# A change to a kernel

A Trainium2 kernel in raw Bass. Each change is traced through the code before it is run; then its result is given, and at the end why.

## The inputs

From the reference program:

~~~python
D_MODEL = 1024
BATCH = 1
SEQ = 256
DEPTH = 1
MEM_LEN = 256
POOL_WINDOWS = (2, 4, 8, 16)
POOL_GROUPS = 4
POOL_GROUP_DIM = D_MODEL // 8
POOL_DIM = POOL_GROUPS * POOL_GROUP_DIM
MLA_HEADS = 8
QK_NOPE_DIM = 128
QK_ROPE_DIM = 64
V_HEAD_DIM = 128
Q_LORA_RANK = 384
KV_LORA_RANK = 256
MLA_V_DIM = MLA_HEADS * V_HEAD_DIM
ROPE_THETA = 10000.0
Q_BLOCK = 128
XATTN_HEADS = 4
XATTN_HEAD_DIM = 128
XATTN_DIM = XATTN_HEADS * XATTN_HEAD_DIM
N_BRANCHES = 3
IN_SPLIT_SIZES = (POOL_DIM, Q_LORA_RANK, KV_LORA_RANK, QK_ROPE_DIM, XATTN_DIM, N_BRANCHES * D_MODEL)
D_IN = sum(IN_SPLIT_SIZES)
N_GROUPS = 4
EXPERTS_PER_GROUP = 8
N_EXPERTS = N_GROUPS * EXPERTS_PER_GROUP
TOP_K = 2
D_EXPERT = D_MODEL // 4
MOE_BLOCK = 128
RMS_EPS = 1e-6
NEG_INF = -1e30
N_HEADS = 16
HEAD_DIM = D_MODEL // N_HEADS
N_MIXERS = 2
CHUNK = 64
LEFT_CHUNKS = 8
BAND = (LEFT_CHUNKS + 1) * CHUNK
REL_CLIP = 128
N_REL = (CHUNK - 1) + REL_CLIP + 1
N_A_LAYERS = (DEPTH + N_MIXERS - 1) // N_MIXERS
def setup_inputs(seed=0):
    out = dict(first_inputs(seed))
    for name, value in second_inputs(seed + 1).items():
        if name != "x":
            out[name + "_2"] = value
    return out
def setup_inputs(seed=0):
    import zlib
    import numpy as np
    out = dict(_drawn_inputs(seed))
    spreads = {}
    factors = {'gate_b': 3.337,
     'mem_norm_g': 2.777,
     'b_router_group': 8.0,
     'b_router_expert': 2.71,
     'g_post_mix_2': 3.501,
     'g_pre_ffn_2': 3.595,
     'g_post_ffn_2': 4.84}
    for name, (base, spread) in spreads.items():
        noise = np.random.default_rng([zlib.crc32(name.encode()), seed]).standard_normal(out[name].shape)
        drawn = base * np.exp(spread * noise) if base else spread * noise
        out[name] = __import__('jax').numpy.asarray(drawn.astype(out[name].dtype))
    for name, factor in factors.items():
        out[name] = (out[name] * factor).astype(out[name].dtype)
    return out
~~~

## The kernel

This version passes the check below. Parts that the changes do not touch are left out, as marked.

~~~python
from contextlib import ExitStack
import numpy as np
import concourse.bass as bass
from concourse import mybir
F = mybir.dt.float32
FR = mybir.dt.float32r
I32 = mybir.dt.int32
ALU = mybir.AluOpType
ACT = mybir.ActivationFunctionType
AX = mybir.AxisListType.X
P = 128
RAW = 6
# ... lines 13 to 17 left out
EPS = 1e-6
# ... lines 19 to 24 left out
G_MIX, G_MEM, G_Q, G_KV, G_POOL, G_MIX2, G_FFN2, G_END = np.cumsum([0, 8, 8, 3, 2, 4, 8, 8]).tolist()
# ... lines 26 to 44 left out
class Queue:
    def __init__(self, sem, chained):
        self.sem, self.chained, self.items, self.n = sem, chained, [], 0
    def tok(self):
        return (self.sem, self.n)
    def __call__(self, fn, *waits, inc=1, free=False):
        waits = [w for w in waits if w is not None]
        if self.chained and not free and self.n:
            waits.append(self.tok())
        self.items.append((fn, waits, inc))
        self.n += inc
        return self.tok()
    def emit(self, eng):
        seen = {}
        for fn, waits, inc in self.items:
            need = {}
            for sem, val in waits:
                key = id(sem)
                if val > seen.get(key, 0) and val > need.get(key, (None, 0))[1]:
                    need[key] = (sem, val)
            for key, (sem, val) in need.items():
# ... lines 66 to 68 left out
            if inc:
                ins.then_inc(self.sem, inc)
class Banks:
    def __init__(self, tensors):
        self.t, self.free, self.order = tensors, [None] * len(tensors), list(range(len(tensors)))
# ... lines 74 to 76 left out
    def give(self, b, tok):
        self.free[b] = tok
        self.order.append(b)
def build(nc, x, mem, positions, w_in, gate_b, w_uq, w_uk, w_uv, pool_w, w_mem_kv, w_br_pool, w_br_mla,
          w_br_mem, w_out, w_gate_e, w_up_e, w_down_e, w_qkv, w_o, w_gate, w_up, w_down,
          gvec, grow, w_route, b_route, rel_ext, cst, cst_pool, out, force_general=False):
    ctx = ExitStack()
    with ctx:
        def sb(name, shape, dt=F):
            return ctx.enter_context(nc.sbuf_tensor(name, shape, dt))
# ... lines 87 to 93 left out
        def sp(fn, *waits):
            sp_items.append((fn, [w for w in waits if w is not None]))
        banks = Banks([ctx.enter_context(nc.psum_tensor(f"ps{i}", [P, 512], F)) for i in range(8)])
        def ps(b):
            return banks.t[b]
        raw = sb("raw", [P, RAW, 2048])
        with ExitStack() as rounded:
            wh, wl, fra, frb = (rounded.enter_context(nc.sbuf_tensor(n, s, FR)) for n, s in (
                ("wh", [P, PIECES, 1024]), ("wl", [P, PIECES, 1024]), ("fra", [P, 8192]), ("frb", [P, 4096])))
        ext = sb("ext", [P, EXT, 2048])
        hTh, hTl = (fra[:, a:a + 2048].rearrange("p (t n) -> p t n", t=8) for a in (0, 2048))
        mTh, mTl = (fra[:, a:a + 2048].rearrange("p (t n) -> p t n", t=8) for a in (4096, 6144))
        ymh, yml = (frb[:, a:a + 1024].rearrange("p (t n) -> p t n", t=4) for a in (0, 1024))
        yph, ypl = (frb[:, a:a + 1024].rearrange("p (t n) -> p t n", t=4) for a in (2048, 3072))
        X = sb("X", [P, 2, 1024])
        H = sb("H", [P, 2, 1024])
        junk = sb("junk", [P, 1024])
        C = sb("C", [P, C_END])
# ... lines 112 to 118 stand in the diff
        posi = sb("posi", [P, 2], I32)
        gb = sb("gb", [P, 2, 1024])
        rt = sb("rt", [P, 640])
        flag = sb("flag", [P, 1], I32)
        ident = C[:, C_ID:C_ID + P]
        def load(dst, src, *waits):
# ... lines 125 to 131 stand in the diff
        raw_count, raw_tok, slot_of = [0] * (RAW + EXT), {}, {}
        free_slots = [(i, None) for i in range(RAW)]
        units, pieces = [], []
        at = {"unit": 0, "piece": 0, "loaded": 0, "split": 0, "late": None, "late_sp": None, "experts": None}
        def unit(key, src, shape, split):
            units.append((key, src, shape, split))
            if split:
                per = max(1, 1024 // shape[1])
                for a in range(0, shape[0], per):
                    pieces.append((len(units) - 1, a, min(per, shape[0] - a)))
# ... lines 142 to 146 left out
        def issue():
            while at["loaded"] < len(units):
# ... lines 149 to 154 left out
                src = units[u][1]
                if u == at["late"]:
                    at["late_sp"] = len(sp_items)
                if len(src.shape) == 4:
                    parts = [(raw_view(u)[:, a, :].rearrange("p (b c) -> p b c", b=src.shape[2]), src[:, a])
                             for a in range(src.shape[1])]
                else:
                    parts = [(raw_view(u), src)]
                for dst, part in parts:
                    sp(lambda e, dst=dst, part=part, z=z: e.dma_start(dst, part).then_inc(s_raw[z], 16), tok)
# ... lines 165 to 211 left out
        def k8(w, c0, c1, key, split=True):
# ... lines 213 to 248 left out
        for c in (0, 2, 4, 1, 3, 5):
            k8(w_qkv[0], 512 * c, 512 * c + 512, ("qkv", c))
# ... lines 251 to 254 left out
        for c in range(12):
            if c < 11:
                for key, w in (("fg", w_gate), ("fu", w_up)):
                    unit((key, c), w[0].rearrange("(k p) n -> p k n", p=P)[:, :, 256 * c:256 * c + 256], (8, 256), True)
            if c:
# ... lines 260 to 266 stand in the diff
            for n, (a, b) in enumerate(pairs):
                last = n == len(pairs) - 1
                t = pe(lambda e, a=a, b=b, n=n, last=last: e.matmul(
# ... lines 270 to 276 stand in the diff
            if bs is None:
                bs = [banks.take() for _ in range(2)]
                first += [banks.free[b] for b in bs]
# ... lines 280 to 285 stand in the diff
                        for n, (a, w) in enumerate(((ah, h), (al, h), (ah, l))):
                            s0, s1 = k0 + kk == 0 and n == 0, k0 + kk == total - 1 and n == 2
                            end = s1 or (kk == k - 1 and i == 1 and n == 2)
                            tok = pe(lambda e, o=ps(bs[i])[:, 0:cols], a=a[:, k0 + kk, sl], w=w[:, kk, :],
                                     s0=s0, s1=s1: e.matmul(o, a, w, start=s0, stop=s1),
                                     t, *first, inc=1 if end else 0)
                            first = []
                done_piece(q, tok)
# ... lines 294 to 306 stand in the diff
                        for n, (a, w) in enumerate(((ah, h), (al, h), (ah, l))):
                            s0, s1 = k0 + kk == 0 and n == 0, k0 + kk == nk - 1 and n == 2
                            end = s1 or (kk == k - 1 and j == m - 1 and n == 2)
                            tok = pe(lambda e, o=ps(bs[j])[:, 0:256], a=a[:, k0 + kk, :], w=w[:, kk, sl],
                                     s0=s0, s1=s1: e.matmul(o, w, a, start=s0, stop=s1),
                                     t, *first, inc=1 if end else 0)
                            first = []
                done_piece(q, tok)
                k0 += k
                yield
            return bs, tok
        def whole(steps):
            while True:
                try:
                    next(steps)
                except StopIteration as end:
                    return end.value
        def beside(main, fill, n):
            for _ in main:
                for _ in range(n):
                    next(fill, None)
        def copy_out(o, b, src, *waits, eng=None):
            t = (eng or act)(lambda e: (e.copy if (eng or act) is act else e.tensor_copy)(o, src), *waits)
            banks.give(b, t)
            return t
        def split_out(oh, ol, b, src, *waits):
            t = act(lambda e: e.copy(oh, src), *waits)
            t = dve(lambda e: e.tensor_tensor(ol, src, oh.bitcast(F), ALU.subtract), t)
# ... lines 335 to 357 stand in the diff
                    b = banks.take()
# ... lines 359 to 397 stand in the diff
            for step in range(heads + 3):
                if step < heads:
                    b, t = scores(step)
                if 0 <= step - 2 < heads:
                    h = step - 2
                    parts, tn = norms.pop(h)
                    bt = banks.take()
                    for n, src in enumerate(parts):
                        t2 = pe(lambda e, bt=bt, n=n, src=src: e.transpose(ps(bt)[:, P * n:P * n + P], src, ident),
                                banks.free[bt], tn, inc=1 if n == len(parts) - 1 else 0)
                    s_free[h % 3] = t2
                    w = P * len(parts)
                    t3 = act(lambda e, bt=bt, h=h, w=w: e.copy(PT[h % 2][:, 0:w], ps(bt)[:, 0:w]), t2, pt_free[h % 2])
                    banks.give(bt, t3)
                    turned[h] = t3
                if step >= 3:
                    h = step - 3
                    tv = values(h, PT[h % 2], turned.pop(h))
                    pt_free[h % 2] = tv
                if step < heads:
                    view, mx, t = soften(step, b, t, S[step % 3], s_free[step % 3])
                    c = 4 * (step % 4)
                    for i in range(2):
                        t = act(lambda e, i=i, view=view, c=c, mx=mx: e.activation(
                            view[i][1], view[i][0], ACT.Exp, bias=mx[:, i:i + 1], scale=view[i][2],
                            accum_out=rt[:, c + i:c + i + 1]), t)
                    if view[0][3] is not None:
                        banks.give(view[0][3], t)
                    exps[step] = (view, c, t)
                if 0 <= step - 1 < heads:
                    h = step - 1
# ... lines 429 to 432 left out
                        tn = dve(lambda e, i=i, view=view, c=c: e.tensor_scalar(
                            view[i][1], view[i][1], rt[:, c + 2 + i:c + 3 + i], None, ALU.mult), t, free=True)
                    norms[h] = ([view[i][1][:, P * off:P * off + P] for i, off in view[2]], tn)
# ... lines 436 to 450 stand in the diff
        fr = [big[:, 8000:8064].rearrange("p (i c) -> p i c", i=2), big[:, 8064:8128].rearrange("p (i c) -> p i c", i=2)]
        posf = st[:, 92:94]
        dve(lambda e: e.tensor_copy(posf, posi[:, :]), d_pos)
        for i in range(2):
            dve(lambda e, i=i: e.tensor_scalar(fr[0][:, i, :], C[:, C_INVF:C_INVF + 32], posf[:, i:i + 1], None,
                                               ALU.mult), d_c)
        for f, shift in ((0, 0.25), (1, 0.0)):
            o = cs[:, f, :, :]
            dve(lambda e, shift=shift: e.tensor_scalar(fr[1], fr[0], float(1 / (2 * np.pi)), shift, ALU.mult, ALU.add))
            dve(lambda e: e.tensor_scalar(fr[1], fr[1], MAGIC, None, ALU.add))
            dve(lambda e: e.tensor_scalar(fr[1], fr[1], -MAGIC, None, ALU.add))
            for n, c in enumerate((TWO_PI_1, TWO_PI_2, TWO_PI_3)):
                src = fr[0] if n == 0 else o
                dve(lambda e, src=src, c=c, o=o: e.scalar_tensor_tensor(o, fr[1], -c, src, ALU.mult, ALU.add))
            if f == 0:
                dve(lambda e, o=o: e.tensor_scalar(o, o, float(np.pi / 2), None, ALU.add))
            dve(lambda e, o=o: e.tensor_scalar(o, o, PI_IN, -PI_IN, ALU.min, ALU.max))
        t_cs0 = dve.tok()
# ... lines 469 to 479 stand in the diff
        def x_scores(h):
            b = banks.take()
            for i in range(2):
# ... lines 483 to 485 left out
        def x_soften(h, b, t, s, sfree):
            mx = st[:, 80 + 2 * (h % 4):82 + 2 * (h % 4)]
# ... lines 488 to 501 left out
        cqT = big[:, 3072:3840].rearrange("p (t n) -> p t n", t=3)
        ckT = big[:, 3840:4352].rearrange("p (t n) -> p t n", t=2)
# ... lines 504 to 506 left out
        knT = big[:, 7936:9984].rearrange("p (t n) -> p t n", t=8)
        vv = H
        lat = big[:, 5888:6656].rearrange("p (i n) -> p i n", i=2)
        kr = big[:, 6656:6912].rearrange("p (i n) -> p i n", i=2)
        lat2 = big[:, 6912:7424].rearrange("p (i n) -> p i n", i=2)
        square = big[:, 7424:7936]
        L3 = [big[:, 8448 + 512 * z:8960 + 512 * z] for z in range(3)]
        toks = {}
        def latents():
            bs, t = yield from stream_tokens("qd", (hTh, hTl), 8, 384)
            rs, t = rstd([ps(b)[:, 0:384] for b in bs], 384, t, scratch=square)
            yield
            for i, b in enumerate(bs):
                t2 = dve(lambda e, i=i, b=b, rs=rs: e.tensor_scalar(lat[:, i, :], ps(b)[:, 0:384], rs[i], None,
# ... lines 521 to 527 stand in the diff
            yield
            for i, b in enumerate(bs):
                src = ps(b)
                dve(lambda e, i=i, src=src, rs=rs: e.tensor_scalar(lat2[:, i, :], src[:, 0:256], rs[i], None,
                                                                   ALU.mult), t, t_cs)
                x1, x2 = src[:, 256:288], src[:, 288:320]
                ct, sn = cosb[:, i, :], sinb[:, i, :]
                tm = L3[2][:, 128 * i:128 * i + 128]
# ... lines 536 to 538 left out
                t2 = dve(lambda e, x1=x1, sn=sn, tm=tm: e.tensor_tensor(tm[:, 96:128], x1, sn, ALU.mult), free=True)
                banks.give(b, t2)
                for z in (0, 64):
                    dve(lambda e, i=i, tm=tm, z=z: e.tensor_tensor(kr[:, i, z:z + 32], tm[:, 0:32], tm[:, 32:64],
                                                                   ALU.subtract), t2, free=True)
# ... lines 544 to 550 stand in the diff
                       inc=i)
            dve(lambda e: e.memset(krT[0][64:128, :], 0.0))
            dve(lambda e: e.memset(krT[1][0:64, :], 0.0))
            dve(lambda e, b=b: e.tensor_copy(krT[0][0:64, :], ps(b)[0:64, 0:256]), t)
            toks["kr"] = dve(lambda e, b=b: e.tensor_copy(krT[1][64:128, :], ps(b)[64:128, 0:256]), t)
            banks.give(b, toks["kr"])
            t_ck = act.tok()
            yield
            u, w, tw = next_raw("uqr")
            for i in range(2):
                b = banks.take()
                t = group(ps(b)[:, :], [(cqT[:, k, P * i:P * i + P], w[:, k, :]) for k in range(3)], banks.free[b],
# ... lines 563 to 567 left out
                ta, tb = (L3[z][:, 0:256].rearrange("p (h c) -> p h c", h=8) for z in (0, 1))
# ... lines 569 to 573 left out
                t2 = dve(lambda e, x1=x1, sn=sn, td=td: e.tensor_tensor(td, x1, sn, ALU.mult), free=True)
                banks.give(b, t2)
                dve(lambda e, o=o, ta=ta, tb=tb: e.tensor_tensor(o[:, :, 0:32], ta, tb, ALU.subtract), pe.tok())
                t2 = dve(lambda e, o=o, tc=tc, td=td: e.tensor_tensor(o[:, :, 32:64], tc, td, ALU.add), free=True)
# ... lines 578 to 648 left out
        merged = big[:, 0:2048].rearrange("p (i n) -> p i n", i=2)
# ... lines 650 to 681 left out
        def branch(br, c, y, nk, t_y):
            n = n_gate[0]
            n_gate[0] += 1
            src = gate_b[0, br:br + 1, 512 * c:512 * c + 512].to_broadcast([P, 512])
            t_gb = load(gbt[n % 2], src, gb_free[n % 2])
            bg, t_g = yield from stream_tokens(("gate", br, c), (hTh, hTl), 8, 512)
# ... lines 688 to 694 left out
            for i in range(2):
# ... lines 696 to 700 left out
                banks.give(bb[i], t)
                if br:
                    dve(lambda e, s=s, m=m: e.tensor_tensor(m, m, s, ALU.add))
        def middle():
            yield from pooling()
            t_yp = dve.tok()
            for c in range(2):
                yield from branch(0, c, (yph, ypl), 4, t_yp)
            for c in range(2):
                yield from branch(2, c, (ymh, yml), 4, t_ym)
        fill = middle()
        beside(attention(8, m_scores, m_soften, m_values, m_finish), fill, 2)
        t_mla = dve.tok()
# ... lines 714 to 745 stand in the diff
                      banks.free[b], act.tok())
        R = rt[:, 64:640]
        def col(a, n):
# ... lines 749 to 754 left out
        rank = C[:, C_RANK:C_RANK + 32].unsqueeze(1).to_broadcast([P, 2, 32])
        def bc(a, n):
            return a.to_broadcast([P, 2, n])
# ... lines 758 to 802 left out
        MO = big[:, 2560:4608].rearrange("p (i n) -> p i n", i=2)
# ... lines 804 to 811 left out
        def select(g):
            z = g % 2
            for i in range(2):
                s_ = sel[z][:, 128 * i:128 * i + 128].rearrange("p (e s) -> p e s", e=4)
                w_ = sel[z][:, 256 + 128 * i:384 + 128 * i].rearrange("p (e s) -> p e s", e=4)
                px = PX[:, i, 4 * g:4 * g + 4].unsqueeze(2).to_broadcast([P, 4, CAP])
                wt = W[:, i, 4 * g:4 * g + 4].unsqueeze(2).to_broadcast([P, 4, CAP])
                io = iota.unsqueeze(1).to_broadcast([P, 4, CAP])
# ... lines 820 to 823 left out
        def gather(g, t):
            z = g % 2
            for a in range(2):
                b = banks.take()
# ... lines 828 to 834 stand in the diff
            for i in range(2):
                tt = pe(lambda e, b=b, i=i: e.transpose(ps(b)[:, P * i:P * i + P], sel[z][:, 256 + P * i:384 + P * i], ident),
                        banks.free[b], inc=i)
            sel_free[z] = tt
            xe_tok[g] = copy_out(CM[z], b, ps(b)[:, 0:256], tt, cm_free[z])
        xe_free, cm_free = [None, None], [None, None]
        def experts(g):
            z = g % 2
            b = banks.take()
            for half_ in range(2):
                for t4 in range(4):
                    u, w, tw = next_raw(("eg", "eu")[half_])
                    w = w.rearrange("p e (k n) -> p e k n", k=2)
                    for k in range(2):
                        kk = 2 * t4 + k
                        for j in range(4):
                            end = k == 1 and j == 3
# ... lines 852 to 858 left out
            t2 = act(lambda e: e.activation(a_, ps(b)[:, 0:256], ACT.Silu), t, dve.tok())
            t2 = dve(lambda e: e.tensor_tensor(a_, a_, ps(b)[:, 256:512], ALU.mult), t2)
            banks.give(b, t2)
            return t2
        def experts_down(g, t2):
# ... lines 864 to 866 left out
            for k in range(2):
                t = pe(lambda e, b=b, k=k: e.transpose(ps(b)[:, P * k:P * k + P], a_[:, P * k:P * k + P], ident),
                       banks.free[b], t2, inc=k)
            t = copy_out(at_, b, ps(b)[:, 0:256], t)
            for c in range(2):
                b = banks.take()
                for k in range(2):
                    u, w, tw = next_raw("ed")
                    for j in range(4):
                        tt = pe(lambda e, b=b, w=w, k=k, j=j: e.matmul(
                            ps(b)[32 * j:32 * j + 32, :], at_[:, P * k + 32 * j:P * k + 32 * j + 32], w[:, j, :],
                            start=(k == 0), stop=(k == 1)), banks.free[b], tw, t, inc=1 if j == 3 else 0)
# ... lines 879 to 885 stand in the diff
                for c in range(2):
# ... lines 887 to 897 stand in the diff
            if g < 7:
                t_s = select(g + 1)
            t2 = experts(g)
            if g < 7:
                gather(g + 1, t_s)
            combine(g, experts_down(g, t2))
        fast = {q: q.n for q in (pe, act, dve)}
        marks = {q: len(q.items) for q in (pe, act, dve)}
        f_go, f_w, f_g, f_s, f_a, f_y, f_end = (sem(n) for n in ("f_go", "f_w", "f_g", "f_s", "f_a", "f_y", "f_end"))
        fast_pe, fast_dve = pe.tok(), dve.tok()
        AG = junk[:, 0:512].rearrange("p (k n) -> p k n", k=2)
        WC = T[0][:, 0:64].rearrange("p (i n) -> p i n", i=2)
        WD = T[0][:, 64:128].rearrange("p (i n) -> p i n", i=2)
# ... lines 911 to 953 left out
        def general_dve(e):
            chain = [0]
            e.wait_ge(*fast_pe)
            e.wait_ge(act.sem, fast[act])
# ... lines 958 to 964 stand in the diff
                e.sem_inc(f_go, 1)
                e.wait_ge(f_s, 1)
                e.sem_clear(f_s)
# ... lines 968 to 970 left out
                for i in range(2):
                    for c in range(2):
                        o = MO[:, i, 512 * c:512 * c + 512]
                        e.scalar_tensor_tensor(o, ps(2 + 2 * i + c)[:, :], WC[:, i, 0:1], o, ALU.mult,
                                               ALU.add).then_inc(f_end, 1)
                e.tensor_copy(WD[:, :, 0:31], WC[:, :, 1:32]).then_inc(f_end, 1)
                e.wait_ge(f_end, 5)
                e.tensor_copy(WC[:, :, 0:31], WD[:, :, 0:31]).then_inc(f_end, 1)
                e.wait_ge(f_end, 6)
# ... lines 980 to 996 stand in the diff
        qT = big[:, 4096:6144].rearrange("p (t n) -> p t n", t=8)
# ... lines 998 to 1004 stand in the diff
        def vals(c):
# ... lines 1006 to 1012 stand in the diff
        def r_scores(h):
            b = banks.take()
            o = 64 * (h % 2)
# ... lines 1016 to 1020 left out
        def r_soften(h, b, t, s, sfree):
            mx = st[:, 80 + 2 * (h % 4):82 + 2 * (h % 4)]
            dve(lambda e: e.scalar_tensor_tensor(s[:, 0:128], ps(b)[:, 0:128], 0.125, bias[:, h, 128:256], ALU.mult,
                                                 ALU.add), t, sfree, t_bias)
# ... lines 1025 to 1036 left out
        def r_finish(h, t):
            if h % 2:
                b = pv_bank[0]
                split_out(mTh[:, h // 2, :], mTl[:, h // 2, :], b, ps(b)[:, 0:256], t)
        def second_half():
            yield from qk(1)
            yield from qk(3)
            yield from vals(1)
        def first_o():
            for c in range(2):
                o_banks.append((yield from stream_tokens(("o", 0, c), (mTh, mTl), 4, 512, toks["o"], total=8))[0])
        o_banks = []
        att = attention(16, r_scores, r_soften, r_values, r_finish)
# ... lines 1050 to 1056 stand in the diff
            next(att)
# ... lines 1058 to 1103 stand in the diff
                    t2 = act(lambda e, s=s, b=bg[j]: e.activation(s, ps(b)[:, 0:256], ACT.Silu), tt, dve.tok())
                    banks.give(bg[j], t2)
                    t2 = dve(lambda e, s=s, o=o, b=bu[j]: e.tensor_tensor(o, s, ps(b)[:, 0:256], ALU.mult), t2)
                    banks.give(bu[j], t2)
                    t2 = act(lambda e, o=o, j=j, z=z: e.copy(ah[z][:, j, :], o), t2, a_free[z])
                    t2 = dve(lambda e, o=o, j=j, z=z: e.tensor_tensor(al[z][:, j, :], o, ah[z][:, j, :].bitcast(F),
                                                                      ALU.subtract), t2)
# ... lines 1111 to 1125 stand in the diff
            q.emit(eng)
            general(eng, body)
            q.items = rest
            q.emit(eng)
        def emit_sp(eng, items, seen):
            for fn, waits in items:
                for s, val in waits:
# ... lines 1133 to 1139 left out
        def _(e):
# ... lines 1141 to 1144 left out
            e.wait_ge(s_out, 32)
        @block.tensor
        def _(e):
            emit(e, pe, marks[pe], general_pe)
        @block.scalar
        def _(e):
            emit(e, act, marks[act], general_act)
        @block.vector
        def _(e):
            emit(e, dve, marks[dve], general_dve)
        @block.gpsimd
        def _(e):
            pool.emit(e)
def kernel(**inputs):
# ... lines 1159 to 1162 left out
    def cols(*names):
# ... lines 1164 to 1185 left out
    args = [nc.dram_tensor(f"in_{n}", v.shape, _mybir.dt.from_np(v.dtype), kind="ExternalInput").ap()
            for n, v in arrays.items()]
    args.append(nc.dram_tensor("out_0", (1, 256, 1024), _mybir.dt.float32, kind="ExternalOutput").ap())
# ... lines 1189 to 1191 left out
~~~

## The check

Each version is built for the chip and then run in the instruction-level simulator with its race detector on. The run must end, and the outputs must be finite and agree with the reference within bounds. A version can fail by a data race, a semaphore race, a deadlock, NaN or inf, wrong values, a read of memory that it has not written, or a refusal by the build. The simulator fills memory that was never written with NaN and refuses most reads of bytes that still belong to an earlier tile. The race detector takes semaphore waits and drains, with what follows from them, as order. Queue order serves between TensorE's matmuls and transposes, except in the row-tile case below; on another engine it does not order a compute instruction's write after an earlier compute instruction's read, whatever the distance. It also counts as data races, when nothing orders them, two engines on one PSUM bank and 32-partition quadrant, reads included; two matmuls from different row tiles of one tiling mode into one bank and quadrant; and two Pool instructions in which different Q7 cores both read or both write the same 16 partitions, the cores being counted from each operand's start partition. A wait on an engine's compute instruction covers its earlier compute instructions. Most reads of SBUF or PSUM bytes last written under another tensor's name are refused, padding included.

## Change 1, to the kernel above

~~~diff
--- before.py
+++ after.py
@@ -112,7 +112,9 @@
         G = sb("G", [P, G_END])
         st = sb("st", [P, 96])
         big = sb("big", [P, 9984])
-        S = [sb(f"S{i}", [P, 512]) for i in range(3)]
+        S3 = sb("S3", [P, 3, 512])
+        S = [S3[:, i, :] for i in range(3)]
+        scr = S3[:, 0:2, :].rearrange("p a n -> p (a n)")
         T = S
         PT = [junk[:, 0:512], junk[:, 512:1024]]
         cs = sb("cs", [P, 2, 2, 32])
@@ -125,7 +127,8 @@
             s = sem(f"d_{len(sp_items)}")
             sp(lambda e: e.dma_start(dst, src).then_inc(s, 16), *waits)
             return (s, 16)
-        d_mem = load(H[:, :, :], mem.rearrange("a (i p) n -> p (a i) n", p=P))
+        mv, xv_ = (v.rearrange("a (i p) n -> p (a i) n", p=P) for v in (mem, x))
+        d_mem = [load(H[:, i, :], mv[:, i, :]) for i in range(2)]
         d_g = load(G[:, :], gvec)
         d_c = load(C[:, :], cst)
         s_raw = [sem(f"s_raw{i}") for i in range(RAW + EXT)]
@@ -260,7 +263,7 @@
                 unit(("fd", c - 1), w_down[0, 256 * c - 256:256 * c, :].rearrange("(k p) n -> p k n", p=P), (2, 1024),
                      True)
         issue()
-        d_x = load(X[:, :, :], x.rearrange("a (i p) n -> p (a i) n", p=P))
+        d_x = [load(X[:, i, :], xv_[:, i, :]) for i in range(2)]
         d_pos = load(posi[:, :], positions)
         def group(o, pairs, *waits, check=True):
             t = None
@@ -270,7 +273,7 @@
                     o, a, b, start=(n == 0), stop=last, skip_group_check=not check),
                     *(waits if n == 0 else ()), inc=1 if last else 0)
             return t
-        def stream_tokens(key, aT, nk, cols, *waits, k0=0, total=None, bs=None):
+        def stream_tokens(key, aT, nk, cols, *waits, k0=0, total=None, bs=None, later=None):
             ah, al = aT
             total = total or nk
             first = list(waits)
@@ -280,6 +283,8 @@
             stop_k = k0 + nk
             while k0 < stop_k:
                 q, h, l, t, _, k = next_piece(key)
+                assert not (later and k0 < 4 < k0 + k)
+                first += [later] if k0 >= 4 else []
                 for kk in range(k):
                     for i in range(2):
                         sl = slice(P * i, P * i + P)
@@ -294,13 +299,15 @@
                 k0 += k
                 yield
             return bs, tok
-        def stream_features(key, aT, nk, cols, *waits):
+        def stream_features(key, aT, nk, cols, *waits, later=None):
             ah, al = aT
             m = cols // P
             bs = [banks.take() for _ in range(m)]
             first, k0 = list(waits) + [banks.free[b] for b in bs], 0
             while k0 < nk:
                 q, h, l, t, _, k = next_piece(key)
+                assert not (later and k0 < 4 < k0 + k)
+                first += [later] if k0 >= 4 else []
                 for kk in range(k):
                     for j in range(m):
                         sl = slice(P * j, P * j + P)
@@ -335,23 +342,40 @@
             banks.give(b, t)
             return t
         stat = [0]
-        def rstd(parts, width, *waits, scratch=None):
-            n = len(parts)
+        half = st[:, 88:90]
+        pool_last = [pool(lambda e: e.memset(half, -0.5))]
+        def columns():
             c = 8 * (stat[0] % 10)
             stat[0] += 1
-            ss, r = st[:, c:c + n], st[:, c + 4:c + 4 + n]
-            t = pool_last[0]
+            return st[:, c:c + 8]
+        def square_act(acc, part, width, *waits, scratch=None):
+            o = junk[:, 0:width] if scratch is None else scratch[:, 0:width]
+            return act(lambda e: e.activation(o, part, ACT.Square, accum_out=acc), pool_last[0], *waits)
+        def square_dve(acc, part, width, *waits):
+            return dve(lambda e: e.tensor_tensor_reduce(scr[:, 0:width], part, part, 1.0, 0.0, ALU.mult, ALU.add, acc),
+                       pool_last[0], pe.tok(), *waits)
+        def root(ss, r, width, *waits, more=None):
+            if more is not None:
+                pool(lambda e: e.tensor_tensor(ss, ss, more, ALU.add), *waits)
+            pool(lambda e: e.tensor_scalar(ss, ss, 1.0 / width, EPS, ALU.mult, ALU.add), *waits, dve.tok())
+            t = pool(lambda e: e.tensor_tensor(r, ss, half[:, 0:ss.shape[1]], ALU.pow))
+            pool_last[0] = t
+            return t
+        def rstd(parts, width, *waits, scratch=None):
+            k, n = columns(), len(parts)
             for i, part in enumerate(parts):
-                t = act(lambda e, i=i, part=part: e.activation((junk if scratch is None else scratch)[:, 0:width], part, ACT.Square,
-                                                               accum_out=ss[:, i:i + 1]), t, *waits)
-            t = pool(lambda e: e.tensor_scalar(ss, ss, 1.0 / width, EPS, ALU.mult, ALU.add), t, dve.tok())
-            t = pool(lambda e: e.tensor_tensor(r, ss, half[:, 0:n], ALU.pow), t)
-            pool_last[0] = t
-            return [r[:, i:i + 1] for i in range(n)], t
-        half = st[:, 88:92]
-        pool_last = [pool(lambda e: e.memset(half, -0.5))]
-        def transposed(src, nt, gcol, store, *waits, tmp=None):
-            t = None
+                t = square_act(k[:, i:i + 1], part, width, *waits, scratch=scratch)
+            t = root(k[:, 0:n], k[:, 4:4 + n], width, t)
+            return [k[:, 4 + i:5 + i] for i in range(n)], t
+        def rstd_halves(parts, width, w0, w1, one="dve"):
+            k = columns()
+            ss = [k[:, i:i + 1] for i in range(2)]
+            r = [k[:, 4 + i:5 + i] for i in range(2)]
+            a0 = square_act(ss[0], parts[0], width, *w0)
+            a1 = (square_dve if one == "dve" else square_act)(ss[1], parts[1], width, *w1)
+            return r, [root(ss[0], r[0], width, a0), root(ss[1], r[1], width, a1)]
+        def transposed(src, nt, gcol, keep_to, *waits, halves=None):
+            toks_ = {}
             for i in range(2):
                 for a in range(0, nt, 4):
                     k = min(4, nt - a)
@@ -359,39 +383,31 @@
                     for j in range(k):
                         t = pe(lambda e, b=b, i=i, a=a, j=j: e.transpose(
                             ps(b)[:, P * j:P * j + P], src[:, i, P * (a + j):P * (a + j) + P], ident),
-                            banks.free[b], *waits, inc=1 if j == k - 1 else 0)
+                            banks.free[b], *waits, halves[i] if halves else None, inc=1 if j == k - 1 else 0)
                     v = ps(b)[:, 0:k * P].rearrange("p (k n) -> p k n", k=k)
+                    o = [d[:, a:a + k, P * i:P * i + P] for d in keep_to]
                     if gcol is None:
-                        t = store(b, a, k, i, v, t)
+                        t = act(lambda e, o=o, v=v: e.copy(o[0], v), t)
+                        if len(o) == 2:
+                            t = dve(lambda e, o=o, v=v: e.tensor_tensor(o[1], v, o[0].bitcast(F), ALU.subtract), t)
                     else:
-                        tb = (tmp or T)[i]
-                        tv = tb[:, 0:k * P].rearrange("p (k n) -> p k n", k=k)
-                        g = G[:, gcol + a:gcol + a + k].unsqueeze(2).to_broadcast([P, k, P])
-                        t = dve(lambda e, tv=tv, v=v, g=g: e.tensor_tensor(tv, v, g, ALU.mult), t, act.tok(), pe.tok())
-                        banks.give(b, t)
-                        t = store(None, a, k, i, tv, t)
-            return t
-        def keep_split(dh, dl):
-            def store(b, a, k, i, v, t):
-                o = [d[:, a:a + k, P * i:P * i + P] for d in (dh, dl)]
-                t = act(lambda e: e.copy(o[0], v), t)
-                t = dve(lambda e: e.tensor_tensor(o[1], v, o[0].bitcast(F), ALU.subtract), t)
-                if b is not None:
+                        t0 = t
+                        for j in range(k):
+                            g = G[:, gcol + a + j:gcol + a + j + 1]
+                            t = act(lambda e, o=o, v=v, g=g, j=j: e.activation(o[0][:, j, :], v[:, j, :], ACT.Copy,
+                                                                              scale=g), t0, free=True)
+                        for j in range(k if len(o) == 2 else 0):
+                            g = G[:, gcol + a + j:gcol + a + j + 1]
+                            t2 = dve(lambda e, o=o, v=v, g=g, j=j: e.scalar_tensor_tensor(
+                                o[1][:, j, :], v[:, j, :], g, o[0][:, j, :].bitcast(F), ALU.mult, ALU.subtract),
+                                t, free=True)
+                        t = t2 if len(o) == 2 else t
                     banks.give(b, t)
-                return t
-            return store
-        def keep(d):
-            def store(b, a, k, i, v, t):
-                t = act(lambda e: e.copy(d[:, a:a + k, P * i:P * i + P], v), t)
-                if b is not None:
-                    banks.give(b, t)
-                return t
-            return store
-        def scaled(dst, src, rs, *waits):
-            t = None
-            for i in range(2):
-                t = dve(lambda e, i=i: e.tensor_scalar(dst[:, i, :], src[:, i, :], rs[i], None, ALU.mult), *waits)
-            return t
+                    toks_[a] = t
+            return [toks_[a] for a in range(0, nt, 4)]
+        def scaled(dst, src, rs, ts, *waits):
+            return [dve(lambda e, i=i: e.tensor_scalar(dst[:, i, :], src[:, i, :], rs[i], None, ALU.mult), ts[i], *waits)
+                    for i in range(2)]
         def attention(heads, scores, soften, values, finish):
             s_free, pt_free = [None] * 3, [None] * 2
             exps, norms, turned = {}, {}, {}
@@ -436,15 +452,15 @@
                 if step >= 3:
                     finish(step - 3, tv)
                 yield
-        rs, t = rstd([H[:, 0, :], H[:, 1, :]], 1024, d_mem)
+        rs, t = rstd_halves([H[:, 0, :], H[:, 1, :]], 1024, [d_mem[0]], [d_mem[1]])
         t = scaled(H, H, rs, t)
-        t_mT = transposed(H, 8, G_MEM, keep_split(mTh, mTl), t, d_c, d_g)
+        t_mT = transposed(H, 8, G_MEM, (mTh, mTl), d_c, d_g, halves=t)
         t_h0 = pe.tok()
         xkT = big[:, 0:1024].rearrange("p (t n) -> p t n", t=4)
         xv = big[:, 1024:2048].rearrange("p (t n) -> p t n", t=2)
         xqT = big[:, 2048:3072].rearrange("p (t n) -> p t n", t=4)
-        bs, t = whole(stream_features(("mkv", 0), (mTh, mTl), 8, 512, t_mT, act.tok()))
-        rs, t2 = rstd([X[:, 0, :], X[:, 1, :]], 1024, d_x)
+        bs, t = whole(stream_features(("mkv", 0), (mTh, mTl), 8, 512, t_mT[0], later=t_mT[1]))
+        rs, t2 = rstd_halves([X[:, 0, :], X[:, 1, :]], 1024, [d_x[0]], [d_x[1]])
         for j, b in enumerate(bs):
             copy_out(xkT[:, j, :], b, ps(b)[:, 0:256], t)
         t2 = scaled(H, X, rs, t2, t_h0)
@@ -469,11 +485,11 @@
         cosb = cs[:, 0, :, :]
         sinb = cs[:, 1, :, :]
         bs, t = whole(stream_tokens(("mkv", 1), (mTh, mTl), 8, 512))
-        t_hT = transposed(H, 8, G_MIX, keep_split(hTh, hTl), t2)
+        t_hT = transposed(H, 8, G_MIX, (hTh, hTl), halves=t2)
         for i, b in enumerate(bs):
             copy_out(xv[:, i, :], b, ps(b)[:, :], t)
         t_cs = act(lambda e: e.activation(cs[:, :, :, :], cs[:, :, :, :], ACT.Sin), t_cs0)
-        bs, t = whole(stream_features("xq", (hTh, hTl), 8, 512, t_hT))
+        bs, t = whole(stream_features("xq", (hTh, hTl), 8, 512, t_hT[0], later=t_hT[1]))
         for j, b in enumerate(bs):
             t_xq = copy_out(xqT[:, j, :], b, ps(b)[:, 0:256], t)
         XS = float(128 ** -0.5)
@@ -521,7 +537,7 @@
                                                                     ALU.mult), t)
                 banks.give(b, t2)
             bs, tt = yield from stream_tokens("kvd", (hTh, hTl), 8, 320)
-            transposed(lat, 3, G_Q, keep(cqT), t2, tmp=L3)
+            transposed(lat, 3, G_Q, (cqT,), t2)
             t_cq = act.tok()
             yield
             rs, t = rstd([ps(b)[:, 0:256] for b in bs], 256, tt, scratch=square)
@@ -544,7 +560,7 @@
                     t3 = dve(lambda e, i=i, tm=tm, z=z: e.tensor_tensor(kr[:, i, z + 32:z + 64], tm[:, 64:96],
                                                                         tm[:, 96:128], ALU.add), t2, free=True)
             yield
-            transposed(lat2, 2, G_KV, keep(ckT), t3, tmp=L3)
+            transposed(lat2, 2, G_KV, (ckT,), t3)
             b = banks.take()
             for i in range(2):
                 t = pe(lambda e, i=i, b=b: e.transpose(ps(b)[:, P * i:P * i + P], kr[:, i, :], ident), banks.free[b], t3,
@@ -714,32 +730,29 @@
         whole(fill)
         for c in range(2):
             whole(branch(1, c, (mTh, mTl), 8, t_mla))
-        t = transposed(merged, 8, None, keep_split(hTh, hTl), dve.tok())
+        t = transposed(merged, 8, None, (hTh, hTl), dve.tok())
         t_sb = pe.tok()
-        d_gffn = load(gb[:, 0, :], grow[0:1, :].to_broadcast([P, 1024]), t)
-        d_gfin = load(gb[:, 1, :], grow[1:2, :].to_broadcast([P, 1024]), t)
+        d_gffn = load(gb[:, 0, :], grow[0:1, :].to_broadcast([P, 1024]), t[1])
+        d_gfin = load(gb[:, 1, :], grow[1:2, :].to_broadcast([P, 1024]), t[1])
+        t_x = [None, None]
         wr = big[:, 0:288].rearrange("p (k n) -> p k n", k=8)
         d_wr = load(wr, w_route.rearrange("p (k n) -> p k n", k=8), t_sb)
         d_br = load(rt[:, 0:36], b_route.to_broadcast([P, 36]), dve.tok())
         for c in range(2):
-            bs, tt = whole(stream_tokens(("out", c), (hTh, hTl), 8, 512, t))
+            bs, tt = whole(stream_tokens(("out", c), (hTh, hTl), 8, 512, t[0], later=t[1]))
             for i, b in enumerate(bs):
                 xs = X[:, i, 512 * c:512 * c + 512]
-                t2 = dve(lambda e, xs=xs, b=b: e.tensor_tensor(xs, xs, ps(b)[:, :], ALU.add), tt)
+                t_x[i] = t2 = dve(lambda e, xs=xs, b=b: e.tensor_tensor(xs, xs, ps(b)[:, :], ALU.add), tt)
                 banks.give(b, t2)
         for z in range(EXT):
             free_slots.append((RAW + z, pe.tok()))
         issue()
         h2T = big[:, 512:2560].rearrange("p (t n) -> p t n", t=8)
-        rs, t = rstd([X[:, 0, :], X[:, 1, :]], 1024, t2)
-        HN = big[:, 2560:4608].rearrange("p (i n) -> p i n", i=2)
-        scaled(HN, X, rs, t, pe.tok())
-        for i in range(2):
-            t = dve(lambda e, i=i: e.tensor_tensor(
-                H[:, i, :].rearrange("p (k c) -> p k c", k=8), HN[:, i, :].rearrange("p (c k) -> p k c", k=8),
-                gb[:, 0, :].rearrange("p (c k) -> p k c", k=8), ALU.mult), d_gffn)
-        t_h2 = t
-        t = transposed(H, 8, None, keep(h2T), t, d_wr)
+        rs, t = rstd_halves([X[:, 0, :], X[:, 1, :]], 1024, [t_x[0]], [t_x[1]])
+        t_h2 = [dve(lambda e, i=i, rs=rs: e.scalar_tensor_tensor(
+            H[:, i, :].rearrange("p (k c) -> p k c", k=8), X[:, i, :].rearrange("p (c k) -> p k c", k=8), rs[i],
+            gb[:, 0, :].rearrange("p (c k) -> p k c", k=8), ALU.mult, ALU.mult), t[i], d_gffn) for i in range(2)]
+        t = transposed(H, 8, None, (h2T,), d_wr, halves=t_h2)
         b = banks.take()
         for i in range(2):
             t = group(ps(b)[:, 64 * i:64 * i + 36], [(h2T[:, k, P * i:P * i + P], wr[:, k, :]) for k in range(8)],
@@ -828,7 +841,7 @@
                 for j in range(4):
                     tt = group(ps(b)[:, P * j:P * j + P],
                                [(H[:, i, P * (4 * a + j):P * (4 * a + j) + P], sel[z][:, P * i:P * i + P]) for i in range(2)],
-                               banks.free[b], t, t_h2)
+                               banks.free[b], t, *t_h2)
                 t3 = copy_out(XE[z][:, 4 * a:4 * a + 4, :], b, ps(b)[:, :].rearrange("p (j n) -> p j n", j=4), tt,
                               xe_free[z])
             b = banks.take()
@@ -879,7 +892,7 @@
                     release(u, tt)
                 t_y = copy_out(YE[:, 512 * c:512 * c + 512], b, ps(b)[:, :], tt, ye_free[0])
             return t_y
-        ye_free = [None]
+        ye_free, t_mo = [None], [None, None]
         def combine(g, t_y):
             z = g % 2
             for i in range(2):
@@ -887,11 +900,10 @@
                     b = banks.take()
                     t = group(ps(b)[:, :], [(CM[z][:, P * i:P * i + P], YE[:, 512 * c:512 * c + 512])], banks.free[b], t_y)
                     o = MO[:, i, 512 * c:512 * c + 512]
-                    if g == 0:
-                        t = dve(lambda e, o=o, b=b: e.tensor_copy(o, ps(b)[:, :]), t)
-                    else:
-                        t = dve(lambda e, o=o, b=b: e.tensor_tensor(o, o, ps(b)[:, :], ALU.add), t)
+                    prior = X[:, i, 512 * c:512 * c + 512] if g == 0 else o
+                    t = dve(lambda e, o=o, b=b, prior=prior: e.tensor_tensor(o, prior, ps(b)[:, :], ALU.add), t)
                     banks.give(b, t)
+                t_mo[i] = t
             ye_free[0] = cm_free[z] = pe.tok()
         gather(0, select(0))
         for g in range(8):
@@ -958,7 +970,7 @@
             e.wait_ge(*fast_dve)
             e.tensor_copy(WC, W).then_inc(f_end, 1)
             e.wait_ge(f_end, 1)
-            e.memset(MO, 0.0).then_inc(f_end, 1)
+            e.tensor_copy(MO, X[:, :, :]).then_inc(f_end, 1)
             e.wait_ge(f_end, 2)
             e.sem_clear(f_end)
             with e.Fori(0, 32):
@@ -980,17 +992,15 @@
                 e.sem_clear(f_end)
             e.sem_inc(f_go, 1)
         split_upto(at["piece"] + AHEAD, pe.tok())
-        for i in range(2):
-            t = dve(lambda e, i=i: e.tensor_tensor(X[:, i, :], X[:, i, :], MO[:, i, :], ALU.add))
-        rs, t = rstd([X[:, 0, :], X[:, 1, :]], 1024, t)
-        scaled(X, X, rs, t)
-        for i in range(2):
-            t = dve(lambda e, i=i: e.tensor_tensor(X[:, i, :], X[:, i, :], gb[:, 1, :], ALU.mult), d_gfin)
-        d_pm = load(gb[:, 0, :], grow[2:3, :].to_broadcast([P, 1024]), t)
-        d_pf = load(gb[:, 1, :], grow[3:4, :].to_broadcast([P, 1024]))
-        rs, t = rstd([X[:, 0, :], X[:, 1, :]], 1024, t)
+        t_all = dve.tok()
+        rs, t = rstd_halves([MO[:, 0, :], MO[:, 1, :]], 1024, [t_mo[0]], [t_mo[1]])
+        t = [dve(lambda e, i=i, rs=rs: e.scalar_tensor_tensor(X[:, i, :], MO[:, i, :], rs[i], gb[:, 1, :], ALU.mult, ALU.mult),
+                 t[i], d_gfin) for i in range(2)]
+        d_pm = load(gb[:, 0, :], grow[2:3, :].to_broadcast([P, 1024]), t_all)
+        d_pf = load(gb[:, 1, :], grow[3:4, :].to_broadcast([P, 1024]), t[1])
+        rs, t = rstd_halves([X[:, 0, :], X[:, 1, :]], 1024, [t[0]], [t[1]], one="act")
         t = scaled(H, X, rs, t, pe.tok())
-        t = transposed(H, 8, G_MIX2, keep_split(hTh, hTl), t)
+        t_h = transposed(H, 8, G_MIX2, (hTh, hTl), halves=t)
         bias = big[:, 0:4096].rearrange("p (h n) -> p h n", h=16)
         d_bias = load(bias, rel_ext, dve.tok(), pe.tok())
         t_bias = pool(lambda e: e.memset(bias[0:64, :, 192:256], NEG), d_bias)
@@ -998,7 +1008,7 @@
         kT = big[:, 6144:8192].rearrange("p (t n) -> p t n", t=8)
         v2_ = H
         def qk(c):
-            bs, tt = yield from stream_features(("qkv", c), (hTh, hTl), 8, 512, t_h)
+            bs, tt = yield from stream_features(("qkv", c), (hTh, hTl), 8, 512, t_h[0], later=t_h[1])
             for j, b in enumerate(bs):
                 d = (qT, kT)[c // 2][:, 4 * (c % 2) + j, :]
                 copy_out(d, b, ps(b)[:, 0:256], tt)
@@ -1006,7 +1016,6 @@
             bs, tt = yield from stream_tokens(("qkv", 4 + c), (hTh, hTl), 8, 512)
             for i, b in enumerate(bs):
                 toks["q", c] = copy_out(v2_[:, i, 512 * c:512 * c + 512], b, ps(b)[:, :], tt)
-        t_h = t
         whole(qk(0))
         whole(qk(2))
         whole(vals(0))
@@ -1050,7 +1059,7 @@
         fill = second_half()
         for step in range(8):
             next(att)
-            for _ in range(2):
+            for _ in range(2 - step % 2):
                 next(fill, None)
         whole(fill)
         for step in range(8, 12):
@@ -1058,46 +1067,56 @@
         toks["o"] = dve.tok()
         beside(att, first_o(), 1)
         t_o = dve.tok()
+        def squares(k, c, i, b, t):
+            return square_act(k[:, 2 * c + i:2 * c + i + 1], ps(b)[:, :], 512, t)
+        def add_normed(k, bs, tsq, row, d_row, done):
+            tr = [root(k[:, i:i + 1], k[:, 4 + i:5 + i], 1024, tsq[i], more=k[:, 2 + i:3 + i]) for i in range(2)]
+            out_t = []
+            for i in range(2):
+                for c in range(2):
+                    b = bs[c][i]
+                    hs = H[:, i, 512 * c:512 * c + 512]
+                    t = dve(lambda e, hs=hs, b=b, i=i, c=c: e.scalar_tensor_tensor(
+                        hs, ps(b)[:, :], k[:, 4 + i:5 + i], gb[:, row, 512 * c:512 * c + 512], ALU.mult, ALU.mult),
+                        tr[i], d_row, free=c > 0)
+                    banks.give(b, t)
+                out_t.append(dve(lambda e, i=i: e.tensor_tensor(X[:, i, :], X[:, i, :], H[:, i, :], ALU.add), t))
+                done(i, out_t[i])
+            return out_t
+        k_o, tsq = columns(), {}
+        tt = None
         for c in range(2):
-            bs, tt = whole(stream_tokens(("o", 4, c), (mTh, mTl), 4, 512, t_o, k0=4, total=8, bs=o_banks[c]))
-            for i, b in enumerate(bs):
-                t = copy_out(H[:, i, 512 * c:512 * c + 512], b, ps(b)[:, :], tt)
-        def add_normed(row, d_row):
-            rs, t = rstd([H[:, 0, :], H[:, 1, :]], 1024, act.tok(), dve.tok())
-            for i in range(2):
-                dve(lambda e, i=i: e.scalar_tensor_tensor(H[:, i, :], H[:, i, :], rs[i], gb[:, row, :], ALU.mult,
-                                                          ALU.mult), t, d_row)
-                t = dve(lambda e, i=i: e.tensor_tensor(X[:, i, :], X[:, i, :], H[:, i, :], ALU.add))
-            return t
-        t = add_normed(0, d_pm)
-        rs, t = rstd([X[:, 0, :], X[:, 1, :]], 1024, t)
+            _, t1 = whole(stream_tokens(("o", 4, c), (mTh, mTl), 4, 512, t_o, k0=4, total=8, bs=o_banks[c]))
+            for i in range(2):
+                tsq[i] = squares(k_o, c, i, o_banks[c][i], t1)
+        t = add_normed(k_o, o_banks, tsq, 0, d_pm, lambda i, t: None)
+        rs, t = rstd_halves([X[:, 0, :], X[:, 1, :]], 1024, [t[0]], [t[1]], one="act")
         t = scaled(H, X, rs, t)
-        t = transposed(H, 8, G_FFN2, keep_split(hTh, hTl), t)
+        t_h = transposed(H, 8, G_FFN2, (hTh, hTl), halves=t)
         acc = [banks.take() for _ in range(4)]
         ah = [frb[:, 512 * z:512 * z + 512].rearrange("p (k n) -> p k n", k=2) for z in range(2)]
         al = [frb[:, 1024 + 512 * z:1536 + 512 * z].rearrange("p (k n) -> p k n", k=2) for z in range(2)]
-        a_free = [None, None]
-        pend = []
+        a_free, acc_tok = [None, None], {}
         def ffn_down(c, t):
             z = c % 2
-            q, h, l, tp, _, k = None, None, None, None, None, None
             for k in range(2):
                 q, h, l, tp, _, _ = next_piece(("fd", c))
                 for i in range(2):
                     sl = slice(P * i, P * i + P)
                     for cc in range(2):
                         for n, (a, w) in enumerate(((ah, h), (al, h), (ah, l))):
-                            end = i == 1 and cc == 1 and n == 2
+                            end = n == 2 and (c == 10 or (i == 1 and cc == 1))
                             tok = pe(lambda e, b=acc[2 * i + cc], a=a[z][:, k, sl], w=w[:, 0, 512 * cc:512 * cc + 512],
                                      s0=(c == 0 and k == 0 and n == 0), s1=(c == 10 and k == 1 and n == 2):
                                      e.matmul(ps(b)[:, :], a, w, start=s0, stop=s1),
                                      tp, t, banks.free[acc[2 * i + cc]] if c == 0 else None, inc=1 if end else 0)
+                        acc_tok[i, cc] = tok
                 done_piece(q, tok)
             a_free[z] = tok
         for c in range(12):
             z = c % 2
             if c < 11:
-                bg, _ = whole(stream_features(("fg", c), (hTh, hTl), 8, 256, t))
+                bg, _ = whole(stream_features(("fg", c), (hTh, hTl), 8, 256, t_h[0], later=t_h[1]))
                 bu, tt = whole(stream_features(("fu", c), (hTh, hTl), 8, 256))
                 for j in range(2):
                     s, o = S[j][:, 0:256], S[j][:, 256:512]
@@ -1111,15 +1130,14 @@
             if c:
                 ffn_down(c - 1, t_a)
             t_a = t2
+        k_f = columns()
         for i in range(2):
             for cc in range(2):
-                b = acc[2 * i + cc]
-                t = copy_out(H[:, i, 512 * cc:512 * cc + 512], b, ps(b)[:, :], pe.tok())
-        add_normed(1, d_pf)
+                tsq[i] = squares(k_f, cc, i, acc[2 * i + cc], acc_tok[i, cc])
         s_out = sem("s_out")
         ov = out.rearrange("a (i p) n -> p (a i) n", p=P)
-        for i in range(2):
-            sp(lambda e, i=i: e.dma_start(ov[:, i, :], X[:, i, :]).then_inc(s_out, 16), dve.tok())
+        add_normed(k_f, [[acc[cc], acc[2 + cc]] for cc in range(2)], tsq, 1, d_pf,
+                   lambda i, t: sp(lambda e: e.dma_start(ov[:, i, :], X[:, i, :]).then_inc(s_out, 16), t))
         def emit(eng, q, mark, body):
             rest = q.items[mark:]
             q.items = q.items[:mark]
~~~

### Trace

1. The hunks in order.
 - S becomes views of one tensor `S3`, with `scr` over its first two rows.
 - mem and x loads split per half.
 - `later` added to both stream functions.
 - `rstd` rebuilt; `half` narrows to st 88:90; new `square_act`, `square_dve`, `root`, `rstd_halves`.
 - `transposed` folds the gain into ScalarE and VectorE, without T.
 - Call sites for H, X, lat, lat2, merged.
 - h2 written without HN.
 - MO seeded from X, in combine and in `general_dve`.
 - Final norm of the first block reads MO.
 - Attention fill becomes 2,1,2,1.
 - The o and ffn outputs are squared from PSUM and normed from PSUM.
 - Output DMAs issue per half.

2. Space and views. `S3` is [P,3,512], the same 6 KiB per partition as three [P,512]. Uses such as `S[j][:, 0:256]` and `T[0][:, 0:64].rearrange` slice a 2-D view as before. `scr` joins two adjacent rows into 1024 contiguous columns, and only 0:width is written. It stays inside `S3`, so no name clash arises.

3. Statistic columns. `c = 8 * (stat[0] % 10)` spans st 0..79; `mx` uses 80..87, `half` 88..89, `posf` 92..93: disjoint. `half[:, 0:ss.shape[1]]` is asked for 1 or 2 columns at the printed calls. `half` is memset on Pool before `root` reads it on Pool, and the squares also wait for `pool_last`. An unseen caller of `rstd` with more than two parts would be too narrow; those lines are left out and none is printed.

4. `rstd_halves`, first call. a0 runs on ScalarE after `d_mem[0]`; a1 on VectorE after `d_mem[1]` and `pe.tok()`. Each load has its own semaphore, raised 16 by one DMA. `root(ss[0])` waits a0 and `dve.tok()`; `root(ss[1])` waits a1. `scaled` takes `ts[i]`, so H[:, i] is overwritten only after its square was read. The column 4+i read by VectorE is written by the pow whose token is `ts[i]`. In a1 both inputs are the same fp32 SBUF region at partition 0, so neither the two-quadrant hang nor the one-PSUM-input limit applies.

5. Does `scr` overwrite S bytes still in use by ScalarE or TensorE? The DVE calls come at mem, x, the post-out X and MO. At the first two, printed S users have not yet run. At the third, the exps on S precede PE transposes that read S, and `pe.tok()` follows them; the transposes waited for the normalising DVE op, which waited for the exp. At MO, `pe.tok()` covers every expert matmul. Later S writers include `soften` on VectorE, the exps, which wait its token, and the ffn silu, which waits `dve.tok()`. Closed on the printed lines.

6. `junk` against PT. `square_act` writes junk without an explicit PE wait. For the o squares the wait is `t1`, a PE token after every `values` matmul, and a wait covers earlier instructions. For X after out, `t_x[0]` comes from a DVE add that waited on the out matmuls. For MO, the wait passed in for a0 is `t_mo[0]`, set before the i=1 combine matmuls. Does an expert buffer live in junk? Those definitions are left out; big columns 4608..9983 could hold them, but that is not shown. The only printed late user of junk is AG, in the general branch.

7. `transposed` with a gain, a=0, i=0, k=4. PE transposes into bank b, token t0. Four activations wait t0 and write o[0][:, j]; four `scalar_tensor_tensor` wait the last activation, compute v*g − hi, and write o[1]. The activations are free of the chain but touch disjoint columns, and the DVE wait on the last covers the other three. The bank is given back with the last DVE token, after both readers. No two engines read it at once. One input is PSUM and one SBUF. G and C are ordered through PE's d_c and d_g waits. Overwriting hTh is safe against earlier matmuls because t0 is a later PE token.

8. Returned tokens. `toks_[a]` ends at i=1. For a=0 that token comes after i=0 a=0, so both halves of k 0..3 are covered. `later` is toks_[4]. Pieces: 512 columns give k=2, so k0=0,2,4,6; 256 columns give k=4, so k0=0,4. `k0 < 4 < k0 + k` is never true. At k0=4 the wait is prepended to that piece's first matmul. For the o stream from k0=4 `later` is None, which `Queue` filters.

9. cqT and ckT are written by ScalarE alone, after t0; callers use `act.tok()`, which still names the last copy. The lat transposes waited t2. Closed.

10. h2 without HN. H was the MLA value tile. The write waits t[i], which descends from `t_x[i]` and so from the out matmuls, later on PE than the value matmuls. The expression is X*rs*gb, same permutation. `gather` waits both halves through `*t_h2`.

11. MO. At g=0, `prior` is X, giving X+y; g=1..7 add onto MO. `general_dve` copies X into MO to match. X is not written between. The final X is MO*rs*gb, equal to the old sequence. `t_mo[0]` ends at g=7, c=1. If the general branch runs, act's a0 reads MO under a token already met; the wait that releases ScalarE from `general_act` is left out. This stays a residual risk. gb row 0 reload waits `t_all`, after t_h2; row 1 waits t[1], after both readers. The bias load over MO waits `dve.tok()`, which follows `root` of a0.

12. Fill cadence. Eight steps advance 12 instead of 16, and `whole(fill)` drains before step 8. A features stream holds four banks whatever the cadence; with a scores bank, a bt and a pv bank that is seven of eight.

13. o tail. `squares` writes column 2c+i; `root` adds 2+i to i, which are c=1 and c=0. `tsq[i]` is the c=1 token and covers c=0. DVE reads bank bs[c][i] after tr[i], so after ScalarE's reads of that bank; ScalarE's remaining read is in another bank. H is overwritten after PE's last v2 read through t1. The c=1 product drops the chain, yet writes its own half, and the X add waits its token.

14. ffn tail. For c=10, `end` is true at n=2 for each (i, cc), so the k=1 pass leaves a token after each bank's stop matmul. The last one (1,1) still serves `done_piece`. Columns 2*cc+i match. Bank list `[[acc[cc], acc[2 + cc]]...]` gives bs[c][i] = acc[2i+c]. Each output DMA waits its own X add; two raise s_out to 32, the value waited for.

15. Every new wait names a token already issued in trace order, so no cycle is formed. The riskiest new access is a0 over MO and junk, while the i=1 adds of `combine` may still run. For MO it is closed by `t_mo[i] = t` (half 0 complete) and disjoint halves; for junk and the general branch it rests partly on unprinted definitions. No fault was reached in the printed lines, so the forecast is a pass.

Verdict before the run: it passes the check (chance of passing: 81 in 100).

### Result

The version passed the check.

## Why change 1 passed

A near version read memory that it had not written, or went out of bounds:

~~~text
RuntimeError: Attempt to read data for sbuf tensor st (id: 17) accessed memory that's uninitialized
~~~

From that version to this one:

~~~diff
--- before.py
+++ after.py
@@ -750,5 +750,5 @@
         h2T = big[:, 512:2560].rearrange("p (t n) -> p t n", t=8)
         rs, t = rstd_halves([X[:, 0, :], X[:, 1, :]], 1024, [t_x[0]], [t_x[1]])
-        t_h2 = [dve(lambda e, i=i: e.scalar_tensor_tensor(
+        t_h2 = [dve(lambda e, i=i, rs=rs: e.scalar_tensor_tensor(
             H[:, i, :].rearrange("p (k c) -> p k c", k=8), X[:, i, :].rearrange("p (c k) -> p k c", k=8), rs[i],
             gb[:, 0, :].rearrange("p (c k) -> p k c", k=8), ALU.mult, ALU.mult), t[i], d_gffn) for i in range(2)]
@@ -995,5 +995,5 @@
         t_all = dve.tok()
         rs, t = rstd_halves([MO[:, 0, :], MO[:, 1, :]], 1024, [t_mo[0]], [t_mo[1]])
-        t = [dve(lambda e, i=i: e.scalar_tensor_tensor(X[:, i, :], MO[:, i, :], rs[i], gb[:, 1, :], ALU.mult, ALU.mult),
+        t = [dve(lambda e, i=i, rs=rs: e.scalar_tensor_tensor(X[:, i, :], MO[:, i, :], rs[i], gb[:, 1, :], ALU.mult, ALU.mult),
                  t[i], d_gfin) for i in range(2)]
         d_pm = load(gb[:, 0, :], grow[2:3, :].to_broadcast([P, 1024]), t_all)
~~~

The easiest place to break is the pair of new fused multiplies that use `rs[i]` directly inside a deferred function. `Queue.__call__` only stores `fn`; `emit` runs later, after `build` has rebound `rs`. A Python lambda looks up a free name when it is called, so the rule comes from the code: a stored function must bind what will change. Here `lambda e, i=i, rs=rs:` does so in both the H multiply and the MO multiply.

The near version had `lambda e, i=i:` in those two places. Both instructions would then be built with the last list bound in `build`, from the `rstd_halves` call on X just before the `G_FFN2` transposes. Its `st` columns are filled by `root` only near the end, which fits the message that `st` was uninitialized. The message does not name the instruction; the H multiply is likely, being the earlier of the two.

The kernel before the change passed `rs` to `scaled`, whose parameter kept each list apart. The rewritten `scaled` still does, so its lambdas need only `i=i`. `latents` already bound `rs=rs`.

On a chip. No chip run of this version is shown, and a pass in the simulator leaves that open.

The trace in hindsight. The forecast was right, but no step checked when `rs` is looked up: steps 10 and 11 treat `X*rs*gb` and `MO*rs*gb` as using the nearest `rs` without citing `rs=rs`. The pass was therefore reached without closing the risk that the near version shows.

Step 6 is false in "The only printed late user of junk is AG": `attention(16, ...)` later writes `PT`, which is `junk`.

Steps 3, 5, 6 and 11 rested partly on left-out lines. In the simulator the result settles the doubts about the width of `half` and about `junk` at MO; the run does not show whether the general branch was taken.

To carry over. When an edit moves a value from a helper's parameter into a lambda that is queued and run later, check that each name rebound afterwards is bound as a default, as `rs=rs` is here.
